# Final layer norm (LN2) redistributed over the Vector, Scalar and Pool engines

A Trainium2 kernel in raw Bass, reviewed for correctness before it was run.

## The reference

~~~python
import jax, jax.numpy as jnp
from jax import lax
import numpy as np
D_MODEL = 1024
BATCH = 1
SEQ = 1024
DEPTH = 1
PLE_DIM = 256
HG_WIDTH = D_MODEL // 2
HG_KDIM = 128
HG_HEADS = HG_WIDTH // HG_KDIM
HG_VDIM = HG_WIDTH // HG_HEADS
HG_CHUNK = 64
FOX_WIDTH = D_MODEL // 2
FOX_HDIM = 64
FOX_HEADS = FOX_WIDTH // FOX_HDIM
FOX_BLOCK = 128
D_FF = 4 * D_MODEL
N_IN = 4 * HG_WIDTH + 3 * FOX_WIDTH + FOX_HEADS + 2 * D_MODEL
LN_EPS = 1e-5
RMS_EPS = 1e-6
DEEPNORM_ALPHA = (2.0 * DEPTH) ** 0.25
DEEPNORM_BETA = (8.0 * DEPTH) ** -0.25
kernel_name = "hybrid_hgrn2_fox_deepnorm_block"
def layer_norm(x, g, b):
    xf = x.astype(jnp.float32)
    mu = jnp.mean(xf, axis=-1, keepdims=True)
    var = jnp.mean(jnp.square(xf - mu), axis=-1, keepdims=True)
    y = (xf - mu) * lax.rsqrt(var + LN_EPS)
    return (y * g.astype(jnp.float32) + b.astype(jnp.float32)).astype(x.dtype)
def hgrn2_lower_bound(lb_logits, layer):
    probs = jax.nn.softmax(lb_logits.astype(jnp.float32), axis=0)
    return jnp.cumsum(probs, axis=0)[layer]
def _hgrn2_chunk_step(state, chunk):
    q_c, k_c, v_c, g_c = chunk
    C = q_c.shape[2]
    b = jnp.cumsum(g_c, axis=2)
    causal = jnp.tril(jnp.ones((C, C), dtype=bool))[:, :, None]
    diff = b[:, :, :, None, :] - b[:, :, None, :, :]
    decay = jnp.exp(jnp.where(causal, diff, -jnp.inf))
    scores = jnp.einsum('bhtk,bhtsk,bhsk->bhts', q_c, decay, k_c)
    o = (jnp.einsum('bhts,bhsv->bhtv', scores, v_c)
         + jnp.einsum('bhtk,bhkv->bhtv', q_c * jnp.exp(b), state))
    b_last = b[:, :, -1:, :]
    new_state = (jnp.exp(b_last[:, :, 0, :])[..., None] * state
                 + jnp.einsum('bhsk,bhsv->bhkv', k_c * jnp.exp(b_last - b), v_c))
    return new_state, o
def hgrn2_branch(q_lin, f_lin, i_lin, og_lin, lb, norm_g):
    B, S, _ = q_lin.shape
    n_chunks = S // HG_CHUNK
    q = jax.nn.silu(q_lin.astype(jnp.float32))
    f = lb + (1.0 - lb) * jax.nn.sigmoid(f_lin.astype(jnp.float32))
    log_f = jnp.log(f)
    k = 1.0 - f
    v = i_lin.astype(jnp.float32)
    def to_chunks(t, d):
        return t.reshape(B, n_chunks, HG_CHUNK, HG_HEADS, d).transpose(1, 0, 3, 2, 4)
    xs = (to_chunks(q, HG_KDIM), to_chunks(k, HG_KDIM), to_chunks(v, HG_VDIM), to_chunks(log_f, HG_KDIM))
    state0 = jnp.zeros((B, HG_HEADS, HG_KDIM, HG_VDIM), jnp.float32)
    _, o = lax.scan(_hgrn2_chunk_step, state0, xs)
    o = o.transpose(1, 0, 3, 2, 4).reshape(B, S, HG_HEADS, HG_VDIM)
    o = o * lax.rsqrt(jnp.mean(jnp.square(o), axis=-1, keepdims=True) + RMS_EPS)
    o = o.reshape(B, S, HG_WIDTH) * norm_g.astype(jnp.float32) * jax.nn.silu(og_lin.astype(jnp.float32))
    return o.astype(q_lin.dtype)
def fox_branch(q_lin, k_lin, v_lin, f_lin, f_bias):
    B, S, _ = q_lin.shape
    def heads(t):
        return t.reshape(B, S, FOX_HEADS, FOX_HDIM).transpose(0, 2, 1, 3)
    q, k, v = heads(q_lin), heads(k_lin), heads(v_lin)
    log_f = jax.nn.log_sigmoid(f_lin.astype(jnp.float32) + f_bias.astype(jnp.float32))
    c = jnp.cumsum(log_f.transpose(0, 2, 1), axis=-1)
    scale = FOX_HDIM ** -0.5
    outs = []
    for blk in range(S // FOX_BLOCK):
        start, end = blk * FOX_BLOCK, (blk + 1) * FOX_BLOCK
        qb = q[:, :, start:end]
        kb, vb = k[:, :, :end], v[:, :, :end]
        logits = jnp.einsum('bhqd,bhkd->bhqk', qb, kb).astype(jnp.float32) * scale
        logits = logits + (c[:, :, start:end, None] - c[:, :, None, :end])
        q_pos = jnp.arange(start, end)
        k_pos = jnp.arange(end)
        mask = k_pos[None, :] <= q_pos[:, None]
        probs = jax.nn.softmax(jnp.where(mask, logits, -jnp.inf), axis=-1)
        outs.append(jnp.einsum('bhqk,bhkd->bhqd', probs.astype(vb.dtype), vb))
    o = jnp.concatenate(outs, axis=2)
    return o.transpose(0, 2, 1, 3).reshape(B, S, FOX_WIDTH)
def setup_inputs(seed: int = 0) -> dict:
    key = jax.random.key(seed)
    ks = jax.random.split(key, 20)
    f32 = jnp.float32
    nrm = lambda k, shape, s: jax.random.normal(k, shape, f32) * s
    beta = DEEPNORM_BETA
    return {
        "x": nrm(ks[0], (BATCH, SEQ, D_MODEL), 1.0),
        "p": nrm(ks[1], (DEPTH, BATCH, SEQ, PLE_DIM), 1.0),
        "ln0_g": 1.0 + nrm(ks[2], (D_MODEL,), 0.02),
        "ln0_b": nrm(ks[3], (D_MODEL,), 0.02),
        "w_in": nrm(ks[4], (DEPTH, D_MODEL, N_IN), D_MODEL ** -0.5),
        "hg_lb": nrm(ks[5], (DEPTH + 1, HG_WIDTH), 1.0),
        "hg_norm_g": 1.0 + nrm(ks[6], (DEPTH, HG_WIDTH), 0.02),
        "fox_fb": jnp.linspace(1.0, 4.0, FOX_HEADS, dtype=f32)[None, :] + nrm(ks[7], (DEPTH, FOX_HEADS), 0.1),
        "w_a": nrm(ks[8], (DEPTH, HG_WIDTH, D_MODEL), beta * HG_WIDTH ** -0.5),
        "w_b": nrm(ks[9], (DEPTH, FOX_WIDTH, D_MODEL), beta * FOX_WIDTH ** -0.5),
        "w_o": nrm(ks[10], (DEPTH, D_MODEL, D_MODEL), beta * D_MODEL ** -0.5),
        "ln1_g": 1.0 + nrm(ks[11], (DEPTH, D_MODEL), 0.02),
        "ln1_b": nrm(ks[12], (DEPTH, D_MODEL), 0.02),
        "w_ff1": nrm(ks[13], (DEPTH, D_MODEL, D_FF), beta * D_MODEL ** -0.5),
        "w_ff2": nrm(ks[14], (DEPTH, D_FF, D_MODEL), beta * D_FF ** -0.5),
        "w_pg": nrm(ks[15], (DEPTH, D_MODEL, D_MODEL), D_MODEL ** -0.5),
        "w_p": nrm(ks[16], (DEPTH, PLE_DIM, D_MODEL), beta * PLE_DIM ** -0.5),
        "ln2_g": 1.0 + nrm(ks[17], (DEPTH, D_MODEL), 0.02),
        "ln2_b": nrm(ks[18], (DEPTH, D_MODEL), 0.02),
    }
def reference(x, p, ln0_g, ln0_b, w_in, hg_lb, hg_norm_g, fox_fb, w_a, w_b, w_o,
              ln1_g, ln1_b, w_ff1, w_ff2, w_pg, w_p, ln2_g, ln2_b):
    sizes = [HG_WIDTH] * 4 + [FOX_WIDTH] * 3 + [FOX_HEADS] + [D_MODEL] * 2
    split_at = [int(s) for s in np.cumsum(sizes)[:-1]]
    h = layer_norm(x, ln0_g, ln0_b)
    for i in range(DEPTH):
        proj = jnp.einsum('bsd,dn->bsn', h, w_in[i])
        (hg_q, hg_f, hg_i, hg_g, fx_q, fx_k, fx_v, fx_f, gate_a, gate_b) = jnp.split(proj, split_at, axis=-1)
        lb = hgrn2_lower_bound(hg_lb, i)
        y_a = hgrn2_branch(hg_q, hg_f, hg_i, hg_g, lb, hg_norm_g[i])
        y_b = fox_branch(fx_q, fx_k, fx_v, fx_f, fox_fb[i])
        merged = (jax.nn.sigmoid(gate_a) * jnp.einsum('bsc,cd->bsd', y_a, w_a[i])
                  + jax.nn.sigmoid(gate_b) * jnp.einsum('bsc,cd->bsd', y_b, w_b[i]))
        mix = jnp.einsum('bsd,de->bse', merged, w_o[i])
        h = layer_norm(DEEPNORM_ALPHA * h + mix, ln1_g[i], ln1_b[i])
        ff = jnp.einsum('bsf,fd->bsd', jnp.square(jax.nn.relu(jnp.einsum('bsd,df->bsf', h, w_ff1[i]))), w_ff2[i])
        ple = jax.nn.sigmoid(jnp.einsum('bsd,de->bse', h, w_pg[i])) * jnp.einsum('bsp,pd->bsd', p[i], w_p[i])
        h = layer_norm(DEEPNORM_ALPHA * h + ff + ple, ln2_g[i], ln2_b[i])
    return h
_drawn_inputs = setup_inputs
def setup_inputs(seed=0):
    import zlib
    import numpy as np
    out = dict(_drawn_inputs(seed))
    spreads = {}
    factors = {'ln0_g': 2.819,
     'ln0_b': 2.917,
     'hg_lb': 6.58,
     'hg_norm_g': 30.343,
     'ln1_g': 7.846,
     'ln1_b': 8.111,
     'ln2_g': 23.703,
     'ln2_b': 23.957,
     'fox_fb': 2.685,
     'w_pg': 3.901}
    for name, (base, spread) in spreads.items():
        noise = np.random.default_rng([zlib.crc32(name.encode()), seed]).standard_normal(out[name].shape)
        drawn = base * np.exp(spread * noise) if base else spread * noise
        out[name] = __import__('jax').numpy.asarray(drawn.astype(out[name].dtype))
    for name, factor in factors.items():
        out[name] = (out[name] * factor).astype(out[name].dtype)
    return out
~~~

## The kernel before

This version passed the check below.

Parts that the change does not touch are left out, as marked.

~~~python
from contextlib import ExitStack
import numpy as np
import concourse.bass as bass
from concourse import mybir
F32 = mybir.dt.float32
F32R = mybir.dt.float32r
BF16 = mybir.dt.bfloat16
U8 = mybir.dt.uint8
ALU = mybir.AluOpType
ACT = mybir.ActivationFunctionType
P = 128
S = 1024
D = 1024
KD = D // P
TT = S // P
HALF = 512
HG = 512
NHG = 4
FX = 512
NFX = 8
NPAIR = 4
FF = 4096
PLE = 256
LN_EPS = 1e-5
RMS_EPS = 1e-6
ALPHA = 2.0 ** 0.25
LEVELS = 8
F_FLOOR = 2.0 ** -63
C_HQ, C_HF, C_HI, C_HGATE = 0, 512, 1024, 1536
C_FQ, C_FK, C_FV, C_FF = 2048, 2560, 3072, 3584
C_GA, C_GB = 3592, 4616
CHUNKS = []
# ... lines 33 to 72 left out
C_VFX = 20
C_AB = 45
C_O = 53
C_PW = 69
C_PG = 71
C_FFN = 79
NG = 8
NPAGES = 51
RAW = 0
SPARE = 2
WHI, WLO = 3, 7
XHI, XLO = 11, 19
PG_X, PG_H, PG_G0, PG_B0 = 27, 36, 38, 39
PG_HQ, PG_HB, PG_HK, PG_GATE = 27, 29, 31, (33, SPARE)
PG_AB, PG_S, PG_KT, PG_ST, PG_T1, PG_T2, PG_T3 = 34, 36, 37, 38, 39, 40, 41
PG_VHG, PG_YA = 42, 46
PG_FQ, PG_FK, PG_CROW, PG_NEGC = 27, 29, 32, (33, 41)
PG_VFX, PG_XP, PG_PT, PG_O, PG_YB = 34, 38, (40, 32), SPARE, 42
PG_GA = [31, 27, 29, 32, 28, 30, 33, 34]
PG_GB = [35, 36, 37, 38, 39, 40, 41, SPARE]
PG_YAH, PG_YAL, PG_YBH, PG_YBL = 11, 15, 19, 23
PG_M1, PG_M2 = 46, 47
PG_MIX = 11
PG_R, PG_G1, PG_B1, PG_PTH, PG_PTL, PG_PRAW = (19, 20, 50), 21, 22, 23, 25, 19
PG_H1H, PG_H1L = 11, 42
PG_ACC = [35, 36, 37, 38, 39, 40, 41, SPARE]
PG_SG = (27, 28, 29, 30)
PG_ACTH, PG_ACTL = 27, 31
PG_RELU, PG_SQ = (21, 22), (25, 26)
PG_OUT, PG_G2, PG_B2 = 19, 23, 24
PG_W0 = 42
BESIDE = {4: (46, 47), 5: (48, 49), 19: (33, 40), 24: (42, 43), 25: (44, 45)}
PARTS, LAST_IN = {}, {}
# ... lines 106 to 108 left out
HI_BY_ACT = range(C_O + 4, C_O + 16)
HG_LEAD = 12
# ... lines 111 to 117 left out
def block_kernel(nc, x, p, ln0_g, ln0_b, w_in, hg_lb, hg_norm_g, fox_fb, w_a, w_b, w_o, ln1_g, ln1_b,
                 w_ff1, w_ff2, w_pg, w_p, ln2_g, ln2_b, c_ident, c_causal, c_masks,
                 h_scratch, c_scratch, out):
    with ExitStack() as ctx:
        sb = lambda name, shape, dt: ctx.enter_context(nc.sbuf_tensor(name, shape, dt))
        sem = lambda name: ctx.enter_context(nc.semaphore(name))
        def view(name, dt, runs, stack):
            found, page = {}, 0
            while page < NPAGES:
                n = runs.get(page, 1)
                t = stack.enter_context(nc.sbuf_tensor(f"{name}{page}", [P, n * 1024], dt))
# ... lines 129 to 153 left out
        stats = sb("stats", [P, 2, 2, 6], F32)
        mv = sb("mv", [P, 2, 2], F32)
        rstd = sb("rstd", [P, 2, 3], F32)
        eps = sb("eps", [P, 2], F32)
        eb_last = sb("eb_last", [P, 2, TT], F32)
# ... lines 159 to 162 left out
        dense = [ctx.enter_context(nc.psum_tensor(f"dense{i}", [P, 2 * HALF], F32)) for i in range(2)]
        mixA = ctx.enter_context(nc.psum_tensor("mixA", [P, 2 * HALF], F32))
        mixB = ctx.enter_context(nc.psum_tensor("mixB", [P, 2 * HALF], F32))
        bankM = [mixA[:, 0:HALF], mixA[:, HALF:], mixB[:, 0:HALF], mixB[:, HALF:]]
        ident_in, consts_in, rows_in, cols_in = sem("ident_in"), sem("consts_in"), sem("rows_in"), sem("cols_in")
        const_set, lb_mx, lb_exp, lb_ready = sem("const_set"), sem("lb_mx"), sem("lb_exp"), sem("lb_ready")
# ... lines 169 to 174 left out
        dve_step, act_step, sig_step, rms_log = sem("dve_step"), sem("act_step"), sem("sig_step"), sem("rms_log")
        var_ready, rs_est = sem("var_ready"), sem("rs_est")
        h_ready, h_turned, h_hi, h_split = sem("h_ready"), sem("h_turned"), sem("h_hi"), sem("h_split")
        h_stored = [sem("h_stored0"), sem("h_stored1")]
# ... lines 179 to 193 left out
        qk_done, x_ready, nmx_ready, p_ready, p_turned, pt_done, pv_done, o_ready = (
            sem("qk_done"), sem("x_ready"), sem("nmx_ready"), sem("p_ready"), sem("p_turned"), sem("pt_done"),
            sem("pv_done"), sem("o_ready"))
        rinv_ready = sem("rinv_ready")
        ot_done, yb_done = sem("ot_done"), sem("yb_done")
        gx_exp, gx_ready = sem("gx_exp"), sem("gx_ready")
        y_hi, y_split = sem("y_hi"), sem("y_split")
        a_used, b_used, m_sum, m_hi, m_split = sem("a_used"), sem("b_used"), sem("m_sum"), sem("m_hi"), sem("m_split")
        mix_ready = sem("mix_ready")
        pe_in, pe_turned, pe_hi, pe_split = sem("pe_in"), sem("pe_turned"), sem("pe_hi"), sem("pe_split")
        rows1_in = sem("rows1_in")
        hr_in = [sem(f"hr_in{i}") for i in range(3)]
        mt_turned, r_done, h1_ready, h1_turned, h1_hi, h1_split = (
            sem("mt_turned"), sem("r_done"), sem("h1_ready"), sem("h1_turned"), sem("h1_hi"), sem("h1_split"))
        pw_ready, pg_done, acc_init = sem("pw_ready"), sem("pg_done"), sem("acc_init")
        relu_done, act_sq, act_hi, act_split, acc_done = (
            sem("relu_done"), sem("act_sq"), sem("act_hi"), sem("act_split"), sem("acc_done"))
        rows2_in = sem("rows2_in")
        fin_turned, fin_ready = sem("fin_turned"), sem("fin_ready")
        out_stored = [sem("out_stored0"), sem("out_stored1")]
        JOB, FREED, CHUNK_OF, USED_BY, SET, BANK, BEFORE = {}, [], [], {}, [], [], []
        def job(name, chunk, freed, on=None):
            JOB[name] = len(FREED)
            SET.append((1 - SET[-1] if SET else 0) if on is None else on)
            BANK.append(0)
            earlier = [j for j in range(len(FREED)) if SET[j] == SET[-1]]
            BEFORE.append(earlier[-1] if earlier else None)
            for c in range(chunk - 3, chunk + 1) if name[0] in ("vhg", "vfx") else (chunk,):
                USED_BY[c] = len(FREED)
            FREED.append(freed)
            CHUNK_OF.append(chunk)
        for t in range(TT):
            job(("vhg", t), C_VHG + 3, (v_ready, t + 1))
        job(("f", 0), 4, (f_exp, 1))
        job(("q", 0), 5, (q_ready, 1))
        for n in range(NHG):
            c = 6 + 3 * n
# ... lines 231 to 292 left out
        def _(sp):
            def load_mlp_chunk(i, g):
                c = C_FFN + i
                sp.wait_ge(w_split, in_group(lambda g: 8 * g + c - 5, g))
                for half in range(2):
                    dst = F(RAW + c % 2, half * HALF, HALF)
                    if i < 4:
                        src = w_views["ff1"][:, 4 * half:4 * half + 4, bass.ds(g * HALF + P * i, P)]
                    else:
                        src = w_views["ff2"][:, bass.ds(g * 4 + 2 * half, 2), 256 * (i - 4):256 * (i - 3)]
                    sp.dma_start(dst.rearrange("q (k n) -> q k n", k=4 if i < 4 else 2), src,
                                 ).then_inc(w_landed[c % 2], 16)
            def load_chunk(c):
# ... lines 306 to 310 left out
                if kind == "ab":
                    src = [w_views["a"][:, 0:4, at:at + P], w_views["b"][:, 0:4, at:at + P]]
                elif kind == "p":
                    src = [w_views["p"][:, k, at:at + HALF] for k in range(2)]
                else:
                    src = [w_views[kind][:, 4 * i:4 * i + 4, at:at + P] for i in range(2)]
                for dst, s in zip(k4, src):
                    if len(s.shape) == 3:
                        dst = dst.rearrange("q (k n) -> q k n", k=s.shape[1])
                    sp.dma_start(dst, s).then_inc(landed, 16)
            def load_negc(hh):
                if hh >= 2:
# ... lines 323 to 350 left out
                    sp.dma_start(F(PG_G1), row(ln1_g[0, :])).then_inc(rows1_in, 16)
                    sp.dma_start(F(PG_B1), row(ln1_b[0, :])).then_inc(rows1_in, 16)
                t = c - (C_O + 13)
                if 0 <= t < TT:
                    if t < 3:
                        sp.wait_ge(pe_turned, 2)
                    else:
                        sp.wait_ge(h1_turned, t - 2)
                    sp.dma_start(F(PG_R[t % 3]), h_scratch[t]).then_inc(hr_in[t % 3], 16)
            for i in range(8):
                load_mlp_chunk(i, 0)
            done(sp, "pw", KD - 1)
            sp.dma_start(F(PG_G2), row(ln2_g[0, :])).then_inc(rows2_in, 16)
            sp.dma_start(F(PG_B2), row(ln2_b[0, :])).then_inc(rows2_in, 16)
            with sp.Fori(1, NG) as g:
                for i in range(8):
                    load_mlp_chunk(i, g)
            for t in range(TT):
                sp.wait_ge(fin_ready, t + 1)
                sp.dma_start(out_t[t], F(PG_OUT + t % 2)).then_inc(out_stored[t % 2], 16)
            for i in range(2):
                sp.wait_ge(out_stored[i], 16 * (TT // 2))
                sp.wait_ge(h_stored[i], 16 * (TT // 2))
        @block.gpsimd
        def _(pool):
            for j in (2, 3):
                pool.wait_ge(w0_hi, j + 1)
                nc.gpsimd.tensor_tensor(R(WLO + j), F(PG_W0 + j), R(WHI + j).bitcast(F32),
                                        ALU.subtract).then_inc(w0_split, 1)
            for c in range(4, C_FFN + 8):
                hi, lo = PARTS[c]
                pool.wait_ge(w_landed[c % 2], 32 * (c // 2 - 1))
                if c in HI_BY_ACT:
                    pool.wait_ge(w_hi_act, HI_BY_ACT.index(c) + 1)
                elif LAST_IN[c] is not None:
                    pool.wait_ge(mm_done, USED_BY[LAST_IN[c]] + 1)
                elif c == 19:
                    pool.wait_ge(kt_turned, 2 * NHG)
                    pool.wait_ge(y_done, 2 * (NHG - 1))
                elif c == 24:
                    pool.wait_ge(o_done, 2 * NHG)
                if c not in HI_BY_ACT:
                    nc.gpsimd.tensor_copy(R(hi), F(RAW + c % 2)).then_inc(w_hi, 1)
                    pool.wait_ge(w_hi, c - 3 if c < HI_BY_ACT[0] else c - 3 - len(HI_BY_ACT))
                nc.gpsimd.tensor_tensor(R(lo), F(RAW + c % 2), R(hi).bitcast(F32),
                                        ALU.subtract).then_inc(w_split, 1)
            with pool.Fori(1, NG) as g:
                for i in range(8):
                    chunk = lambda g: C_FFN + 8 * g + i
                    hi, lo = PARTS[chunk(1)]
                    raw = F(RAW + chunk(1) % 2)
                    pool.wait_ge(w_landed[chunk(1) % 2], in_group(lambda g: 32 * (chunk(g) // 2 - 1), g))
                    pool.wait_ge(mm_done, in_group(lambda g: USED_BY[LAST_IN[chunk(g)]] + 1, g))
                    nc.gpsimd.tensor_tensor(R(hi), raw, ones[:, 0:1].to_broadcast([P, 1024]), ALU.mult).then_inc(w_hi, 1)
                    pool.wait_ge(w_hi, in_group(lambda g: chunk(g) - 3 - len(HI_BY_ACT), g))
                    nc.gpsimd.tensor_tensor(R(lo), raw, R(hi).bitcast(F32), ALU.subtract).then_inc(w_split, 1)
        @block.tensor
        def _(pe):
            mm = nc.tensor.matmul
            def three_pass(out2, whi, wlo, xhi2, xlo2, first, last):
                for o, x_ in zip(out2, xhi2):
                    mm(o, whi, x_, start=first, stop=False)
                for o, x_ in zip(out2, xlo2):
                    mm(o, whi, x_, start=False, stop=False)
                for o, x_ in zip(out2, xhi2):
                    ins = mm(o, wlo, x_, start=False, stop=last)
                return ins
            def begin(j):
                if CHUNK_OF[j] < 4:
                    pe.wait_ge(w0_split, 4)
                else:
                    pe.wait_ge(w_split, CHUNK_OF[j] - 3)
                if BEFORE[j] is not None:
                    pe.wait_ge(*FREED[BEFORE[j]])
            def end(ins, j):
# ... lines 426 to 436 left out
            def feature_job(name, col, stride, acts_hi, acts_lo, ready=None, cut=halves, begun=None):
# ... lines 438 to 443 left out
                K = len(acts_hi)
# ... lines 445 to 471 left out
            for t in range(TT + 1):
                if t < TT:
                    dst = (mixA, mixB)[t % 2]
                    pe.wait_ge(h_ready, t + 1)
                    if t >= 2:
                        pe.wait_ge(h_split, t - 1)
                    for k in range(KD):
                        ins = nc.tensor.transpose(dst[:, k * P:(k + 1) * P], F(PG_H + t % 2, k * P, P), ident[:, :])
                    ins.then_inc(h_turned, 1)
                if t >= 1:
# ... lines 482 to 553 left out
            def scores(G):
# ... lines 555 to 566 left out
                L = (i + 1) * P
# ... lines 568 to 618 left out
            def turn_embeddings():
                pe.wait_ge(pe_in, 16)
                pe.wait_ge(yb_done, NPAIR)
                for k in range(2):
                    for t in range(TT):
                        ins = nc.tensor.transpose((mixA, mixB)[k][:, t * P:(t + 1) * P],
                                                  F(PG_PRAW + t // 4, (t % 4) * PLE + k * P, P), ident[:, :])
                    ins.then_inc(pe_turned, 1)
            def turn_mix(t):
# ... lines 628 to 632 left out
                for k in range(KD):
                    ins = nc.tensor.transpose(mixA[:, k * P:(k + 1) * P], F(PG_MIX + k, t * P, P), ident[:, :])
                ins.then_inc(mt_turned, 1)
            def turn_h1(t):
# ... lines 637 to 641 left out
                for k in range(KD):
                    ins = nc.tensor.transpose(mixB[:, k * P:(k + 1) * P], F(PG_R[t % 3], k * P, P), ident[:, :])
                ins.then_inc(h1_turned, 1)
            def emb_job(m):
# ... lines 646 to 679 left out
                for _ in feature_job(("pg", m), 0, P, h1_hi_p, h1_lo_p):
                    pass
            act_hi_p = [R(PG_ACTH + k) for k in range(4)]
            act_lo_p = [R(PG_ACTL + k) for k in range(4)]
            def hidden(g):
                for m in range(4):
                    mlp_job(lambda g: ("ff1", 4 * g + m), g, 0, P, h1_hi_p, h1_lo_p)
            def group(g):
                hidden(g)
                for m in range(KD):
                    mlp_job(lambda g: ("ff2", 8 * g + m), g, (m % 2) * P, 256, act_hi_p, act_lo_p,
                            (act_split, lambda k: in_group(lambda g: 4 * g + k + 1, g)) if m == 0 else None)
            group(0)
            with pe.Fori(1, NG - 1) as g:
                group(g)
            hidden(NG - 1)
            def turn_result(t):
                if t >= 2:
                    pe.wait_ge(fin_ready, t - 1)
                for k in range(KD):
                    ins = nc.tensor.transpose((mixA, mixB)[t % 2][:, k * P:(k + 1) * P],
                                              F(PG_ACC[k], t * P, P), ident[:, :])
                ins.then_inc(fin_turned, 1)
            for h in range(4):
                cut = lambda ap: [ap[:, h * 2 * P:(h + 1) * 2 * P]]
                for m in range(KD):
                    for _ in feature_job(("last", h, m), (m % 2) * P, 256, act_hi_p, act_lo_p,
                                         (act_split, lambda k: 4 * (NG - 1) + k + 1) if m == h == 0 else None, cut):
                        pass
                    if h and m in (1, 5):
                        pe.wait_ge(acc_done, 8 * (NG - 1) + 8 * h)
                        turn_result(2 * (h - 1) + m // 4)
            pe.wait_ge(acc_done, 8 * (NG - 1) + 4 * KD)
            for t in range(TT - 2, TT):
                turn_result(t)
        @block.scalar
        def _(act):
            A = nc.scalar.activation
# ... lines 718 to 724 left out
            act.wait_ge(const_set, 4)
            def rstd_estimate(tile):
                i = tile % 2
                act.wait_ge(var_ready, tile + 1)
                A(rstd[:, i, 0:1], mv[:, i, 1:2], ACT.Ln, bias=eps[:, 0:1]).then_inc(act_step, 1)
                act.wait_ge(act_step, tile + 1)
                A(rstd[:, i, 0:1], rstd[:, i, 0:1], ACT.Exp, scale=-0.5).then_inc(rs_est, 1)
            x_hi_all = R(XHI, 0, KD * 1024).rearrange("q (k n) -> q k n", k=KD)
            def store_values(page, name, t, count):
# ... lines 734 to 739 left out
            for t in range(TT + 1):
                if t + 1 < TT:
                    rstd_estimate(t + 1)
                if t < TT:
                    act.wait_ge(h_turned, t + 1)
                    nc.scalar.copy(x_hi_all[:, :, t * P:(t + 1) * P],
                                   (mixA, mixB)[t % 2][:, :].rearrange("q (k n) -> q k n", k=KD)).then_inc(h_hi, 1)
                    act.dma_start(h_scratch[t], F(PG_H + t % 2)).then_inc(h_stored[t % 2], 16)
                if t >= 1:
                    store_values(PG_VHG, "vhg", t - 1, 0)
            def neg_exp(page, sem_, *name):
                done(act, *name)
                A(F(page), out_of(*name)[:, :], ACT.Exp, scale=-1.0).then_inc(sem_, 1)
            def own_step(ins):
                count[0] += 1
                ins.then_inc(sig_step, 1)
                act.wait_ge(sig_step, count[0])
            def sig_exp(page, *name):
                done(act, *name)
                own_step(A(F(page), out_of(*name)[:, :], ACT.Exp, scale=-1.0))
            def sig_log(page):
                own_step(A(F(page), F(page), ACT.Ln, bias=1.0))
            def sig_end(page, sem_):
                A(F(page), F(page), ACT.Exp, scale=-1.0).then_inc(sem_, 1)
            def sigmoid(page, sem_, *name):
                done(act, *name)
# ... lines 766 to 774 left out
            def eb_part(n):
                if n:
                    act.wait_ge(o_done, 2 * n)
                A(F(PG_T1), F(PG_HB + n % 2), ACT.Exp).then_inc(eb_exp, 1)
            def scaled_copy(page, sem_, scale, *name):
                done(act, *name)
                nc.scalar.mul(F(page), out_of(*name)[:, :], scale).then_inc(sem_, 1)
            act.wait_ge(lb_mx, 1)
            A(lbt[:, 2:4, :], lbt[:, 0:2, :], ACT.Exp).then_inc(lb_exp, 1)
# ... lines 784 to 794 left out
            for n in range(NHG):
# ... lines 796 to 838 left out
                for hf in range(2):
                    t3 = F(PG_T3, hf * HALF, HALF)
                    act.wait_ge(rms_done, 2 * n + hf + 1)
                    A(t3, bankM[hf], ACT.Ln, bias=eps[:, 1:2]).then_inc(rms_log, 1)
                    act.wait_ge(rms_log, 2 * n + hf + 1)
                    A(t3, t3, ACT.Exp, scale=-0.5).then_inc(rs_ready, 1)
                if nxt < NHG:
                    sig_end(PG_GATE[nxt % 2], g_exp)
            neg_exp(PG_GA[0], gx_exp, "gx", 0)
            tmp = F(PG_XP)[0:NFX, :]
            act.wait_ge(c_abs, 1)
            A(tmp, tmp, ACT.Exp, scale=-1.0).then_inc(c_exp, 1)
            act.wait_ge(c_exp, 1)
            A(tmp, tmp, ACT.Ln, bias=1.0).then_inc(c_log, 1)
            for t in range(TT):
                store_values(PG_VFX, "vfx", t, 8)
            G_PAGES = PG_GA + PG_GB
            act.wait_ge(c_stored, 16)
            for G in range(16 * NPAIR + 3):
# ... lines 858 to 866 left out
                if G >= 18 and (G - 18) % 16 == 0:
                    n = (G - 18) // 16
                    act.wait_ge(ot_done, n + 1)
                    nc.scalar.copy(F(PG_YB + n), mixA[:, :]).then_inc(yb_done, 1)
                if G < 64:
                    L = (G % 8 + 1) * P
                    act.wait_ge(nmx_ready, G + 1)
                    x_ = F(PG_XP + G % 2, 0, L)
                    if G >= 4:
                        act.wait_ge(rinv_ready, G - 3)
                    A(x_, x_, ACT.Exp, bias=nmx[:, G % 2, :], accum_out=psm[:, G % 4, :]).then_inc(p_ready, 1)
                if 1 <= G < 65:
                    L = ((G - 1) % 8 + 1) * P
                    act.wait_ge(p_turned, G)
                    if G >= 3:
                        act.wait_ge(pv_done, G - 2)
                    nc.scalar.copy(F(PG_PT[(G - 1) % 2], 0, L), mixB[:, 0:L]).then_inc(pt_done, 1)
            for i in range(3):
                sig_log(G_PAGES[i])
# ... lines 886 to 898 left out
            def pe_parts():
                for k in range(2):
                    act.wait_ge(pe_turned, k + 1)
                    nc.scalar.copy(R(PG_PTH + k), (mixA, mixB)[k][:, :]).then_inc(pe_hi, 1)
            h1_hi_all = R(PG_H1H, 0, KD * 1024).rearrange("q (k n) -> q k n", k=KD)
            def h1_high(t):
                act.wait_ge(h1_turned, t + 1)
                nc.scalar.copy(h1_hi_all[:, :, t * P:(t + 1) * P],
                               mixB[:, :].rearrange("q (k n) -> q k n", k=KD)).then_inc(h1_hi, 1)
            for h in range(2):
                for m in range(KD):
# ... lines 910 to 937 left out
                else:
                    act.wait_ge(acc_init, m - 3)
                    sigmoid(sg, pg_done, "pg", m)
            nc.scalar.preload_act_table_set("natural_log_exp_and_others")
            act.wait_ge(acc_init, KD)
            def hidden(g):
                for m in range(4):
                    act.wait_ge(mm_done, in_group(lambda g: JOB["ff1", 4 * g + m] + 1, g))
                    if not (isinstance(g, int) and 4 * g + m < 2):
                        act.wait_ge(act_split, in_group(lambda g: 4 * g + m - 1, g))
                    A(F(PG_RELU[m % 2]), out_of("ff1", 4 * like(g) + m)[:, :], ACT.Relu).then_inc(relu_done, 1)
                    act.wait_ge(relu_done, in_group(lambda g: 4 * g + m + 1, g))
                    A(R(PG_ACTH + m), F(PG_RELU[m % 2]), ACT.Square).then_inc(act_hi, 1)
            hidden(0)
            with act.Fori(1, NG) as g:
                hidden(g)
            for t in range(TT):
                rstd_estimate(2 * TT + t)
        @block.vector
        def _(dve):
            V = nc.vector
            count = [0]
            def then(ins):
                count[0] += 1
                ins.then_inc(dve_step, 1)
                dve.wait_ge(dve_step, count[0])
            V.memset(ones[:, :], 1.0).then_inc(const_set, 1)
            V.memset(mean_w[:, :], 1.0 / P).then_inc(const_set, 1)
            V.memset(eps[:, 0:1], LN_EPS).then_inc(const_set, 1)
            V.memset(eps[:, 1:2], RMS_EPS).then_inc(const_set, 1)
            def norm_stats(src, i):
                V.bn_stats(stats[:, i, 0, :], src[:, 0:HALF])
                then(V.bn_stats(stats[:, i, 1, :], src[:, HALF:]))
                V.bn_aggr(mv[:, i, :], stats[:, i, :, :]).then_inc(var_ready, 1)
            def norm_apply(dst, src, i, g, b, tile):
                est, work, res = (rstd[:, i, j:j + 1] for j in range(3))
                dve.wait_ge(var_ready, tile + 1)
                then(V.scalar_tensor_tensor(out=dst, in0=src, scalar=mv[:, i, 0:1], in1=g,
                                            op0=ALU.subtract, op1=ALU.mult))
                dve.wait_ge(rs_est, tile + 1)
                then(V.tensor_tensor(work, est, est, ALU.mult))
                then(V.scalar_tensor_tensor(out=work, in0=mv[:, i, 1:2], scalar=LN_EPS, in1=work,
                                            op0=ALU.add, op1=ALU.mult))
                then(V.tensor_scalar(work, work, -0.5, 1.5, ALU.mult, ALU.add))
                then(V.tensor_tensor(res, est, work, ALU.mult))
                return V.scalar_tensor_tensor(out=dst, in0=dst, scalar=res, in1=b,
                                              op0=ALU.mult, op1=ALU.add)
            def low_part(lo_all, hi_all, src, t):
                cols = slice(t * P, (t + 1) * P)
                return V.tensor_tensor(lo_all[:, :, cols], src[:, :].rearrange("q (k n) -> q k n", k=KD),
                                       hi_all[:, :, cols].bitcast(F32), ALU.subtract)
            all8 = lambda page: R(page, 0, KD * 1024).rearrange("q (k n) -> q k n", k=KD)
            for t in range(-1, TT + 1):
                if t + 1 < TT:
                    dve.wait_ge(x_in[t + 1], 16)
                    norm_stats(F(PG_X + t + 1), (t + 1) % 2)
                if 0 <= t < TT:
                    if t == 0:
                        dve.wait_ge(rows_in, 32)
                    if t >= 2:
                        dve.wait_ge(h_turned, t - 1)
                        dve.wait_ge(h_stored[t % 2], 16 * (t // 2))
                    norm_apply(F(PG_H + t % 2), F(PG_X + t), t % 2, F(PG_G0), F(PG_B0), t).then_inc(h_ready, 1)
                if t == 0:
                    for j in range(2):
                        dve.wait_ge(w0_hi, j + 1)
                        V.tensor_tensor(R(WLO + j), F(PG_W0 + j), R(WHI + j).bitcast(F32),
                                        ALU.subtract).then_inc(w0_split, 1)
                if t >= 1:
                    dve.wait_ge(h_hi, t)
                    low_part(all8(XLO), all8(XHI), (mixA, mixB)[(t - 1) % 2], t - 1).then_inc(h_split, 1)
            for i in range(2):
                dve.wait_ge(h_stored[i], 16 * (TT // 2))
# ... lines 1011 to 1013 left out
            V.tensor_copy(causal[:, :], F(PG_T3, 0, P))
            then(V.tensor_copy(masks[:, :, :], F(PG_T2).rearrange("q (a n) -> q a n", n=P)))
            then(V.memset(F(PG_S), 0.0))
            dve.wait_ge(cols_in, 64)
            then(V.tensor_tensor(lbt[:, 2, :], lbl[:, 0, :], lbl[:, 1, :], ALU.max))
            V.tensor_tensor(lbt[:, 0, :], lbl[:, 0, :], lbt[:, 2, :], ALU.subtract)
            V.tensor_tensor(lbt[:, 1, :], lbl[:, 1, :], lbt[:, 2, :], ALU.subtract).then_inc(lb_mx, 1)
            dve.wait_ge(lb_exp, 1)
            then(V.tensor_tensor(lbt[:, 0, :], lbt[:, 2, :], lbt[:, 3, :], ALU.add))
            then(V.reciprocal(lbt[:, 1, :], lbt[:, 0, :]))
            then(V.tensor_tensor(lb[:, :], lbt[:, 2, :], lbt[:, 1, :], ALU.mult))
            then(V.tensor_scalar(omlb[:, :], lb[:, :], -1.0, 1.0, ALU.mult, ALU.add))
            def q_part(n):
                q = F(PG_HQ + n % 2)
                dve.wait_ge(q_exp, n + 1)
                V.tensor_tensor(q, out_of("q", n)[:, :], q, ALU.mult).then_inc(q_ready, 1)
            def f_part(n):
                b, k = F(PG_HB + n % 2), F(PG_HK + n % 2)
                dve.wait_ge(f_exp, n + 1)
                then(V.tensor_scalar(b, b, omlb[:, n:n + 1], lb[:, n:n + 1], ALU.mult, ALU.add))
                then(V.tensor_scalar(k, b, -1.0, 1.0, ALU.mult, ALU.add))
                V.tensor_scalar(b, b, F_FLOOR, None, ALU.max).then_inc(f_ready, 1)
            def decay_part(n):
# ... lines 1037 to 1046 left out
                V.tensor_tensor(F(PG_T2).rearrange("q (c n) -> q c n", n=P),
                                bt[:, :, P - 1:P].to_broadcast([P, TT, P]), bt, ALU.subtract).then_inc(kd_sub, 1)
            def kd_part(n):
                dve.wait_ge(kd_exp, n + 1)
# ... lines 1051 to 1055 left out
            def level_sub(n, hl):
# ... lines 1057 to 1061 left out
                mid = mid.to_broadcast([P, HALF // (2 * m), m])
                V.tensor_tensor(to_early, mid, early, ALU.subtract)
                V.tensor_tensor(to_late, late, mid, ALU.subtract).then_inc(ab_sub, 1)
            def level_mul(n, hl):
                m, hf = 64 >> (hl // 2), hl % 2
# ... lines 1067 to 1139 left out
            for G in range(16 * NPAIR + 2):
                if G < 64:
# ... lines 1142 to 1149 left out
                    V.tensor_tensor_reduce(out=F(PG_XP + G % 2, 0, L), in0=mixA[:, 0:L],
                                           in1=F(PG_NEGC[hh % 2], 0, L), scale=1.0, scalar=-3.0e38,
                                           op0=ALU.add, op1=ALU.max,
                                           accum_out=mx[:, G % 2, :]).then_inc(x_ready, 1)
# ... lines 1154 to 1165 left out
            for k in range(8):
                dve.wait_ge(y_hi, k + 1)
                src, hi, lo = ((F(PG_YA + k), PG_YAH + k, PG_YAL + k) if k < 4
                               else (F(PG_YB + k - 4), PG_YBH + k - 4, PG_YBL + k - 4))
                V.tensor_tensor(R(lo), src, R(hi).bitcast(F32), ALU.subtract).then_inc(y_split, 1)
            dve.wait_ge(gx_ready, 3)
            dve.wait_ge(gx_exp, 16)
            for m in range(KD + 1):
# ... lines 1174 to 1183 left out
                if m >= 1:
                    i = m - 1
                    dve.wait_ge(m_hi, i + 1)
                    V.tensor_tensor(R(PG_GB[i]), F(PG_M1 + 2 * (i % 2)), R(PG_GA[i]).bitcast(F32),
                                    ALU.subtract).then_inc(m_split, 1)
            for k in range(2):
                dve.wait_ge(pe_hi, k + 1)
                V.tensor_tensor(R(PG_PTL + k), (mixA, mixB)[k][:, :], R(PG_PTH + k).bitcast(F32),
                                ALU.subtract).then_inc(pe_split, 1)
            def h1_low(t):
                dve.wait_ge(h1_hi, t + 1)
                low_part(all8(PG_H1L), all8(PG_H1H), mixB, t).then_inc(h1_split, 1)
            dve.wait_ge(rows1_in, 32)
            for t in range(TT + 1):
# ... lines 1198 to 1200 left out
                if t < TT:
                    r = F(PG_R[t % 3])
                    dve.wait_ge(hr_in[t % 3], 16 * (t // 3 + 1))
                    dve.wait_ge(mt_turned, t + 1)
                    V.scalar_tensor_tensor(out=r, in0=r, scalar=ALPHA, in1=mixA[:, :], op0=ALU.mult,
                                           op1=ALU.add).then_inc(r_done, 1)
                    dve.wait_ge(r_done, t + 1)
                    norm_stats(r, t % 2)
                    norm_apply(r, r, t % 2, F(PG_G1), F(PG_B1), TT + t).then_inc(h1_ready, 1)
                if 2 <= t < 4:
                    h1_low(t - 2)
                elif t > 4:
                    h1_low(t - 1)
            for m in range(KD):
                sg, acc = F(PG_SG[m % 4]), F(PG_ACC[m])
                dve.wait_ge(pg_done, 4 + m + 1)
                dve.wait_ge(pw_ready, m + 1)
                then(V.tensor_tensor(acc, acc, sg, ALU.mult))
                then(V.scalar_tensor_tensor(out=acc, in0=R(PG_H1H + m).bitcast(F32), scalar=ALPHA, in1=acc,
                                            op0=ALU.mult, op1=ALU.add))
                V.scalar_tensor_tensor(out=acc, in0=R(PG_H1L + m).bitcast(F32), scalar=ALPHA, in1=acc,
                                       op0=ALU.mult, op1=ALU.add).then_inc(acc_init, 1)
            dve.wait_ge(acc_init, KD)
            def hidden(g):
                for m in range(4):
# ... lines 1226 to 1228 left out
                    V.tensor_tensor(sq, r, r, ALU.mult).then_inc(act_sq, 1)
                    dve.wait_ge(act_sq, count_)
                    dve.wait_ge(act_hi, count_)
                    V.tensor_tensor(R(PG_ACTL + m), sq, R(PG_ACTH + m).bitcast(F32),
                                    ALU.subtract).then_inc(act_split, 1)
            def group(g):
                hidden(g)
                for m in range(KD):
                    acc = F(PG_ACC[m])
                    dve.wait_ge(mm_done, in_group(lambda g: JOB["ff2", 8 * g + m] + 1, g))
                    if not (isinstance(g, int) and g == 0):
                        dve.wait_ge(acc_done, in_group(lambda g: 8 * (g - 1) + m + 1, g))
                    V.tensor_tensor(acc, out_of("ff2", 8 * like(g) + m)[:, :], acc, ALU.add).then_inc(acc_done, 1)
            group(0)
            with dve.Fori(1, NG - 1) as g:
                group(g)
            hidden(NG - 1)
            def result_tile(t):
                src = (mixA, mixB)[t % 2][:, :]
                dve.wait_ge(fin_turned, t + 1)
                norm_stats(src, t % 2)
                if t >= 2:
                    dve.wait_ge(out_stored[t % 2], 16 * (t // 2))
                norm_apply(F(PG_OUT + t % 2), src, t % 2, F(PG_G2), F(PG_B2), 2 * TT + t).then_inc(fin_ready, 1)
            dve.wait_ge(rows2_in, 32)
            for h in range(4):
                for m in range(KD):
                    acc = F(PG_ACC[m], h * 2 * P, 2 * P)
                    at = BANK[JOB["last", h, m]] * HALF
                    done(dve, "last", h, m)
                    dve.wait_ge(acc_done, 8 * (NG - 2) + m + 1)
                    V.tensor_tensor(acc, out_of("last", h, m)[:, at:at + 2 * P], acc, ALU.add).then_inc(acc_done, 1)
                    if h and m in (1, 5):
                        result_tile(2 * (h - 1) + m // 4)
            for t in range(TT - 2, TT):
                result_tile(t)
_INS = ["x", "p", "ln0_g", "ln0_b", "w_in", "hg_lb", "hg_norm_g", "fox_fb", "w_a", "w_b", "w_o", "ln1_g", "ln1_b",
        "w_ff1", "w_ff2", "w_pg", "w_p", "ln2_g", "ln2_b"]
def constants():
    eye = np.eye(P, dtype=np.float32)
    s, t = np.arange(P)[:, None], np.arange(P)[None, :]
    causal = np.where(t > s, -1.0e30, 0.0).astype(np.float32)
    masks = np.zeros((P, LEVELS, P), np.float32)
    for lv in range(LEVELS - 1):
        m = 64 >> lv
        masks[:, lv, :] = (s // (2 * m) == t // (2 * m)) & (s % (2 * m) < m) & (t % (2 * m) >= m)
    masks[:, LEVELS - 1, :] = s == t
    return {"c_ident": eye, "c_causal": causal, "c_masks": masks}
def kernel(**inputs):
    import numpy as _np
    import concourse.bacc as _bacc
    from concourse import mybir as _mybir
    from concourse.bass_utils import run_bass_kernel_spmd as _run
    nc = _bacc.Bacc("TRN2", target_bir_lowering=False, num_devices=1)
    arrays, args = {}, []
    named = [(n, _np.ascontiguousarray(inputs[n])) for n in _INS] + list(constants().items())
    for name, a in named:
        arrays[f"in_{name}"] = a
        args.append(nc.dram_tensor(f"in_{name}", a.shape, _mybir.dt.from_np(a.dtype), kind="ExternalInput").ap())
    args.append(nc.dram_tensor("h_scratch", (TT, P, D), F32).ap())
    args.append(nc.dram_tensor("c_scratch", (NFX, S), F32).ap())
    args.append(nc.dram_tensor("out_h", (1, S, D), F32, kind="ExternalOutput").ap())
# ... lines 1291 to 1294 left out
~~~

## The change

The last layer norm ran almost wholly on the Vector engine, which also had to accumulate the last feed-forward products. The new version leaves only the statistics and the Newton refinement of the reciprocal deviation there, and has it form `-mean * rstd` as a bias. The Scalar engine then normalises each tile straight out of PSUM with one `Identity` activation, which also frees the PSUM buffer earlier for the next transposes. The Pool engine, idle by then, applies the gain and shift for seven tiles, and the Vector engine applies them to the eighth, where it has nothing else left to do.

~~~diff
--- before.py
+++ after.py
@@ -208,9 +208,10 @@
         pw_ready, pg_done, acc_init = sem("pw_ready"), sem("pg_done"), sem("acc_init")
         relu_done, act_sq, act_hi, act_split, acc_done = (
             sem("relu_done"), sem("act_sq"), sem("act_hi"), sem("act_split"), sem("acc_done"))
         rows2_in = sem("rows2_in")
-        fin_turned, fin_ready = sem("fin_turned"), sem("fin_ready")
+        fin_turned, ln2_scale, ln2_z, ln2_zg, fin_ready, last_ready = (
+            sem("fin_turned"), sem("ln2_scale"), sem("ln2_z"), sem("ln2_zg"), sem("fin_ready"), sem("last_ready"))
         out_stored = [sem("out_stored0"), sem("out_stored1")]
         JOB, FREED, CHUNK_OF, USED_BY, SET, BANK, BEFORE = {}, [], [], {}, [], [], []
         def job(name, chunk, freed, on=None):
             JOB[name] = len(FREED)
@@ -365,9 +366,12 @@
             with sp.Fori(1, NG) as g:
                 for i in range(8):
                     load_mlp_chunk(i, g)
             for t in range(TT):
-                sp.wait_ge(fin_ready, t + 1)
+                if t < TT - 1:
+                    sp.wait_ge(fin_ready, t + 1)
+                else:
+                    sp.wait_ge(last_ready, 1)
                 sp.dma_start(out_t[t], F(PG_OUT + t % 2)).then_inc(out_stored[t % 2], 16)
             for i in range(2):
                 sp.wait_ge(out_stored[i], 16 * (TT // 2))
                 sp.wait_ge(h_stored[i], 16 * (TT // 2))
@@ -403,8 +407,15 @@
                     pool.wait_ge(mm_done, in_group(lambda g: USED_BY[LAST_IN[chunk(g)]] + 1, g))
                     nc.gpsimd.tensor_tensor(R(hi), raw, ones[:, 0:1].to_broadcast([P, 1024]), ALU.mult).then_inc(w_hi, 1)
                     pool.wait_ge(w_hi, in_group(lambda g: chunk(g) - 3 - len(HI_BY_ACT), g))
                     nc.gpsimd.tensor_tensor(R(lo), raw, R(hi).bitcast(F32), ALU.subtract).then_inc(w_split, 1)
+            pool.wait_ge(rows2_in, 32)
+            for t in range(TT - 1):
+                o = F(PG_OUT + t % 2)
+                pool.wait_ge(ln2_z, t + 1)
+                nc.gpsimd.tensor_tensor(o, o, F(PG_G2), ALU.mult).then_inc(ln2_zg, 1)
+                pool.wait_ge(ln2_zg, t + 1)
+                nc.gpsimd.tensor_tensor(o, o, F(PG_B2), ALU.add).then_inc(fin_ready, 1)
         @block.tensor
         def _(pe):
             mm = nc.tensor.matmul
             def three_pass(out2, whi, wlo, xhi2, xlo2, first, last):
@@ -694,9 +705,9 @@
                 group(g)
             hidden(NG - 1)
             def turn_result(t):
                 if t >= 2:
-                    pe.wait_ge(fin_ready, t - 1)
+                    pe.wait_ge(ln2_z, t - 1)
                 for k in range(KD):
                     ins = nc.tensor.transpose((mixA, mixB)[t % 2][:, k * P:(k + 1) * P],
                                               F(PG_ACC[k], t * P, P), ident[:, :])
                 ins.then_inc(fin_turned, 1)
@@ -952,8 +963,13 @@
             with act.Fori(1, NG) as g:
                 hidden(g)
             for t in range(TT):
                 rstd_estimate(2 * TT + t)
+                act.wait_ge(ln2_scale, t + 1)
+                if t >= 2:
+                    act.wait_ge(out_stored[t % 2], 16 * (t // 2))
+                A(F(PG_OUT + t % 2), (mixA, mixB)[t % 2][:, :], ACT.Identity, scale=rstd[:, t % 2, 2:3],
+                  bias=rstd[:, t % 2, 1:2]).then_inc(ln2_z, 1)
         @block.vector
         def _(dve):
             V = nc.vector
             count = [0]
@@ -968,19 +984,22 @@
             def norm_stats(src, i):
                 V.bn_stats(stats[:, i, 0, :], src[:, 0:HALF])
                 then(V.bn_stats(stats[:, i, 1, :], src[:, HALF:]))
                 V.bn_aggr(mv[:, i, :], stats[:, i, :, :]).then_inc(var_ready, 1)
-            def norm_apply(dst, src, i, g, b, tile):
+            def newton(i):
                 est, work, res = (rstd[:, i, j:j + 1] for j in range(3))
-                dve.wait_ge(var_ready, tile + 1)
-                then(V.scalar_tensor_tensor(out=dst, in0=src, scalar=mv[:, i, 0:1], in1=g,
-                                            op0=ALU.subtract, op1=ALU.mult))
-                dve.wait_ge(rs_est, tile + 1)
                 then(V.tensor_tensor(work, est, est, ALU.mult))
                 then(V.scalar_tensor_tensor(out=work, in0=mv[:, i, 1:2], scalar=LN_EPS, in1=work,
                                             op0=ALU.add, op1=ALU.mult))
                 then(V.tensor_scalar(work, work, -0.5, 1.5, ALU.mult, ALU.add))
                 then(V.tensor_tensor(res, est, work, ALU.mult))
+            def norm_apply(dst, src, i, g, b, tile):
+                res = rstd[:, i, 2:3]
+                dve.wait_ge(var_ready, tile + 1)
+                then(V.scalar_tensor_tensor(out=dst, in0=src, scalar=mv[:, i, 0:1], in1=g,
+                                            op0=ALU.subtract, op1=ALU.mult))
+                dve.wait_ge(rs_est, tile + 1)
+                newton(i)
                 return V.scalar_tensor_tensor(out=dst, in0=dst, scalar=res, in1=b,
                                               op0=ALU.mult, op1=ALU.add)
             def low_part(lo_all, hi_all, src, t):
                 cols = slice(t * P, (t + 1) * P)
@@ -1243,14 +1262,17 @@
             with dve.Fori(1, NG - 1) as g:
                 group(g)
             hidden(NG - 1)
             def result_tile(t):
-                src = (mixA, mixB)[t % 2][:, :]
+                i = t % 2
+                work, res = rstd[:, i, 1:2], rstd[:, i, 2:3]
                 dve.wait_ge(fin_turned, t + 1)
-                norm_stats(src, t % 2)
-                if t >= 2:
-                    dve.wait_ge(out_stored[t % 2], 16 * (t // 2))
-                norm_apply(F(PG_OUT + t % 2), src, t % 2, F(PG_G2), F(PG_B2), 2 * TT + t).then_inc(fin_ready, 1)
+                norm_stats((mixA, mixB)[i][:, :], i)
+                dve.wait_ge(var_ready, 2 * TT + t + 1)
+                dve.wait_ge(rs_est, 2 * TT + t + 1)
+                newton(i)
+                V.scalar_tensor_tensor(out=work, in0=mv[:, i, 0:1], scalar=-1.0, in1=res,
+                                       op0=ALU.mult, op1=ALU.mult).then_inc(ln2_scale, 1)
             dve.wait_ge(rows2_in, 32)
             for h in range(4):
                 for m in range(KD):
                     acc = F(PG_ACC[m], h * 2 * P, 2 * P)
@@ -1261,8 +1283,12 @@
                     if h and m in (1, 5):
                         result_tile(2 * (h - 1) + m // 4)
             for t in range(TT - 2, TT):
                 result_tile(t)
+            o = F(PG_OUT + 1)
+            dve.wait_ge(ln2_z, TT)
+            then(V.tensor_tensor(o, o, F(PG_G2), ALU.mult))
+            V.tensor_tensor(o, o, F(PG_B2), ALU.add).then_inc(last_ready, 1)
 _INS = ["x", "p", "ln0_g", "ln0_b", "w_in", "hg_lb", "hg_norm_g", "fox_fb", "w_a", "w_b", "w_o", "ln1_g", "ln1_b",
         "w_ff1", "w_ff2", "w_pg", "w_p", "ln2_g", "ln2_b"]
 def constants():
     eye = np.eye(P, dtype=np.float32)
~~~

## The check

The check is the build for the chip, then a run in the instruction-level simulator with its race detector on. The run must end, and the outputs must be finite and agree with the reference within bounds. The ways it can end:

A. it passes
B. a data race: two accesses to the same memory (SBUF, PSUM or DRAM) that nothing orders, a PSUM bank conflict among them
C. a semaphore race: a wait that different increments can meet, or an increment or clear that is not ordered with a wait and can change what the wait sees
D. deadlock or hang: instructions wait on each other for ever, whether the build finds the cycle, the simulator stops, or the run times out
E. NaN or inf turns up in an output or on the way
F. wrong values: finite, but they differ from the reference by more than the check allows
G. a read of memory that was never written or still holds another tile's data, or an access out of bounds
H. the build refuses the kernel: no space, an operand or instruction that the hardware rules do not allow, or a check of the builder such as low-precision accumulation
I. the chip stops the program with an error

## The review, before the run

**PSUM `mixA`/`mixB`.** PE writes tile t, DVE reads it in `norm_stats`, and ACT reads it in the `Identity` activation.
- ACT waits `ln2_scale, t + 1`, which follows DVE's `bn_stats`, so the two readers do not share a bank.
- PE refills with `pe.wait_ge(ln2_z, t - 1)`, meaning Identity(t-2) is complete, and both readers are covered transitively.
- Neighbouring tiles lie in different two-bank tensors, so ACT on t-1 beside DVE or PE on t is not a collision.

**`rstd` slots.** This place needs the most care, because slots 1 and 2 are now read by another engine.
- Newton(t) on DVE overwrites slots 1 and 2 of parity t%2, which Identity(t-2) reads. DVE has waited `fin_turned, t + 1`; PE reached that only after `ln2_z >= t - 1`, so the read is finished.
- `newton` ends in `then(...)`, so `res` has landed before the bias op reads it. The bias op carries `ln2_scale`, so ACT sees both slots.
- Slot 0 is rewritten by ACT after `var_ready` for t. That comes after Newton(t-2) completed on DVE.
- `mv` is rewritten only after `fin_turned`, behind both ACT's Ln and the bias op of t-2.

**`PG_OUT` pages 19 and 20.**
- ACT writes tile t after `out_stored[t % 2] >= 16 * (t // 2)`: 16 at t=2 and 3, 48 at t=6 and 7. These are exactly the earlier stores of that page.
- No later store on that page can be in flight at that wait, because it depends on this write.
- Pool waits `ln2_z, t + 1` and separates its two in-place operations with `ln2_zg`. SP stores after `fin_ready`.
- Tile 7 uses page `PG_OUT + 1`, matching 7 % 2. DVE waits `ln2_z, TT`, then multiplies and adds with a wait between, and SP waits `last_ready`.
- The first ACT write follows DVE's `ln2_scale`, so it inherits the ordering that DVE's former write had against LN1's use of those pages.

**Counts.**
- `ln2_scale` and `ln2_z` reach 8; `ln2_zg` and `fin_ready` reach 7. SP asks `fin_ready` for at most 7, then `last_ready` 1.
- Each `out_stored` reaches 64, as the closing wait asks.
- `var_ready` and `rs_est` still reach 24, with tile index `2 * TT + t`.
- Each new semaphore has a single incrementing engine.

**Deadlock.**
- DVE in `result_tile(t)` waits `rs_est`, so ACT must have passed Identity(t-1). That may wait for store t-3, hence Pool t-3, hence Identity(t-3). The chain only goes backwards.
- PE's `turn_result(2)` at h=2, m=1 needs Identity(0), which needs DVE's `result_tile(0)` at h=1, m=1, an earlier point in both streams.
- Tiles 6 and 7 need `ln2_z` 5 and 6, from tiles 4 and 5 handled during h=3.
- Pool finishes all weight splits first. The h=0 jobs already consume all four ff2 chunks of the last group, so no split waits on a result tile.

**Inputs.** Pool waits `rows2_in, 32`, the full count of both loads, and DVE keeps its own wait. G2 and B2 are only read afterwards.

**Legality.** Pool touches only SBUF. The activation takes per-partition `[P,1]` scale and bias, which the Trainium skill's ScalarE page allows; it also says identity is in every table set. All operands start at partition 0. Four more semaphores are added, and the listing does not show the total; the visible part is below the 256 on the core, of which some are reserved.

**Numerics.** `(x*rstd - mean*rstd)*g + b` equals the old form up to a few fp32 roundings. The bias has the right sign: `mv * -1.0 * res`. LN0 and LN1 keep the same operations after `newton` was factored out.

The least trusted place is the reuse of `rstd` slots 1 and 2 across DVE and ACT. Its ordering runs through PE rather than a direct wait, but it holds.

Chances: A 91%, B 3%, C 1%, D 1%, E 0.5%, F 1%, G 0.5%, H 1.5%, I 0.5%.

Forecast: A.

## The result

The version passed the check.

## Which parts matter

Each of these was run through the same check:

- the change without its part at lines 369 to 407 (from `sp.wait_ge(fin_ready, t + 1)`) of the kernel before: deadlocked ("DeadlockException: Deadlock detected! / simulate(): machine quiescent with 13 timeline(s) still parked — deadlock: /   core 0 I-11609: parked on SemWait { wait: SyncWait { sync_type: semaphore, id: 133, ant_name: Some("rs_est"), wait_mode: sem_ge_imm, wait_value: Some(20), wait_reg: None }, receive_overhead_ns: 7 }")
- the change without its part at lines 1247 to 1265 (from `src = (mixA, mixB)[t % 2][:, :]`) of the kernel before: deadlocked ("DeadlockException: Deadlock detected! / simulate(): machine quiescent with 28 timeline(s) still parked — deadlock: /   core 0 I-1001: parked on DeviceAcquire { device: Engine { engine: Pool, component: WAIT_STAGE }, role: OTHER, parts: DeviceParts { mask: 65535, mode: 0 } }")

## Why

The version holds because every hand-over in the new chain DVE, ACT, Pool or DVE, SP has its own counted semaphore. Every reuse of a buffer also waits, directly or through another engine, for that buffer's last reader. The check passed with the race detector on.

**Run without lines 369 to 407.** This range covers SP's new waits and Pool's whole gain-and-shift loop.
- Nothing then increments `fin_ready`, so SP never passes `sp.wait_ge(fin_ready, t + 1)` at t=0 and `out_stored` stays at 0.
- ACT at t=2 first runs `rstd_estimate(2 * TT + t)`, which brings `rs_est` to 8 + 8 + 3 = 19. It then stops at `act.wait_ge(out_stored[t % 2], 16 * (t // 2))`, asking for 16.
- DVE's `result_tile(3)` asks for 2·8 + 3 + 1 = 20, which only ACT's next trip would supply. The message shows `rs_est` with `wait_value: Some(20)`, so the count fits.
- In code order, ACT's wait for the store precedes its fourth estimate. DVE therefore waits for ACT, ACT for SP, and SP for the missing Pool loop. It is a missing producer, not a cycle.

**Run without lines 1247 to 1265.** This restores the old `result_tile` and drops DVE's tail, so nothing increments `ln2_scale`.
- By the code, ACT makes its first LN2 estimate and then stops at `act.wait_ge(ln2_scale, t + 1)`.
- `ln2_z` stays at 0, so Pool stops at `pool.wait_ge(ln2_z, t + 1)`. PE stops no later than `pe.wait_ge(acc_done, 8 * (NG - 1) + 8 * h)` at h=2, m=1, which asks for 72, so it does not reach `turn_result(2)`.
- DVE can finish tile 0 and then lacks the second LN2 estimate. It stalls in `result_tile(1)` at h=1, m=5, with `acc_done` at 56 + 8 + 6 = 70.
- The one line printed shows an instruction queued for Pool's wait stage. That fits, but it does not name the semaphore.

**PSUM reuse.** PE refills `mixA` or `mixB` for t after `pe.wait_ge(ln2_z, t - 1)`, that is, after `Identity` has finished on t-2. DVE's reads of that tile end before `ln2_scale`, so they are covered too. Waiting on `ln2_scale` here would let PE overwrite a bank that ACT is still reading (not run).

**`rstd` slots 1 and 2.** DVE writes them for t, and ACT read them for t-2. DVE has no direct wait on `ln2_z` here. Its `fin_turned, t + 1` comes after PE's wait on `ln2_z`, and that closes the hazard. DVE also waits for ACT's `rs_est` of tile t before `newton(i)`, and ACT issues that estimate after `Identity` of t-2. The pass does not show which of the two paths the detector relied on.

**`PG_OUT`.** ACT waits for 16·(t // 2), exactly the earlier stores of the page. Pool separates its in-place multiply and add with `pool.wait_ge(ln2_zg, t + 1)`. Without ACT's wait, `Identity` could write a page that a store is still reading (not run).

**Tile 7.** Pool stops at `range(TT - 1)`, so `fin_ready` ends at 7. SP therefore switches to `last_ready`, and DVE's tail uses `PG_OUT + 1`, which is the page of 7 % 2. Leaving SP at `fin_ready` 8 would hang the last store (not run).

**Numerics.** `mv * -1.0 * res` is the right bias for `x * res + bias`. The gain and shift then follow; the old form multiplied by the gain before the reciprocal deviation.

The two runs show that the Pool/SP part and the DVE part are each needed as a whole. They do not isolate any single wait. Pool's `rows2_in` wait looks covered already by DVE's, through `ln2_scale` and `ln2_z`, but that is not run. No timing and no error margin are shown.

## On a chip

The pass does not show that the chip's own `Ln`, `Exp` and `Identity` results keep the output within the bounds. The Trainium skill's page "ScalarE: Activation LUTs" says that each function's table is generated to its own error budget, 400 ULP for exp and 1 for identity; the Newton step in the code refines only the reciprocal deviation that `Ln` and `Exp` estimate. Whether moving work to Pool saves time beside a busy Vector engine is also open, and nothing shown measures it.

## The review in hindsight

The forecast was right. The step that decided it was following each reuse back to its last reader across engines, above all for the `rstd` slots: "PE reached that only after `ln2_z >= t - 1`, so the read is finished."

The deadlock paragraph was borne out by a run. It says that `result_tile(t)` waits for `rs_est`, so ACT "must have passed Identity(t-1)", which "may wait for store t-3, hence Pool t-3". With the Pool loop and SP's new waits removed, DVE stopped at `rs_est` 20. That is t=3, waiting through ACT's t=2 on the store of tile 0, as that chain predicts.

The counts (`fin_ready` to 7, then `last_ready` once) and the page parity of tile 7 agree with the code. One omission shows: for the `rstd` slots the review credits only the path through PE, although DVE's `rs_est` wait also follows ACT's read in ACT's program order.

## What to carry to other kernels

When one engine's loop is split into a pipeline over several engines, list every semaphore with its producer or producers and its final count. Then follow each wait back to a producer, and on through the waits ahead of that producer on its own engine, since in both runs here a removed stage stalled engines that do not wait on it directly. For each scratch slot or PSUM bank that a new engine now reads, find the wait that puts the next write after that read, even if it runs through a third engine. The Trainium skill's page "PSUM — Partial Sum Buffer" adds that two engines on one bank and quadrant at once is an error, even when both only read.
